# A change to a kernel

A Trainium2 kernel in Tile. Each change is traced through the code before it is run; then its result is given, and at the end why.

## The inputs

From the reference program:

~~~python
D_MODEL = 1024
BATCH = 1
SEQ = 512
DEPTH = 2
DEC_BATCH = 1
DEC_SEQ = 256
PAST_LEN = 128
GRID_W = 64
HEAD_DIM = 64
NA_HEADS = 8
NA_WIDTH = NA_HEADS * HEAD_DIM
NA_WIN_H_MAX = 8
NA_WIN_W = 16
GQA_Q_HEADS = 8
GQA_KV_HEADS = 2
GQA_Q_WIDTH = GQA_Q_HEADS * HEAD_DIM
GQA_KV_WIDTH = GQA_KV_HEADS * HEAD_DIM
ROPE_AXIS_DIM = HEAD_DIM // 2
ROPE_THETA = 10000.0
Q_BLOCK = 128
EPS = 1e-6
IN_SPLITS = (NA_WIDTH, NA_WIDTH, NA_WIDTH, NA_WIDTH,
             GQA_Q_WIDTH, GQA_KV_WIDTH, GQA_KV_WIDTH, GQA_Q_WIDTH,
             D_MODEL, D_MODEL)
D_IN = sum(IN_SPLITS)
kernel_name = "hybrid_natten_gqa_axial_encoder"
_drawn_inputs = setup_inputs
def setup_inputs(seed: int = 0) -> dict:
    key = jax.random.key(seed)
    ks = jax.random.split(key, 16)
    f32 = jnp.float32
    d = D_MODEL
    nrm = lambda k, shape: jax.random.normal(k, shape, dtype=f32)
    return {
        "x_prompt": nrm(ks[0], (BATCH, SEQ, d)),
        "x_sample": nrm(ks[1], (DEC_BATCH, DEC_SEQ, d)),
        "c_prompt": nrm(ks[2], (BATCH, d)),
        "c_sample": nrm(ks[3], (DEC_BATCH, d)),
        "norm_g": 1.0 + 0.02 * nrm(ks[4], (DEPTH, d)),
        "w_ada": nrm(ks[5], (DEPTH, d, 3 * d)) * (0.5 * d ** -0.5),
        "b_ada": 0.01 * nrm(ks[6], (DEPTH, 3 * d)),
        "w_in": nrm(ks[7], (DEPTH, d, D_IN)) * d ** -0.5,
        "b_gate": 0.01 * nrm(ks[8], (DEPTH, 2 * d)),
        "rpb": 0.02 * nrm(ks[9], (DEPTH, NA_HEADS, 2 * NA_WIN_H_MAX - 1, 2 * NA_WIN_W - 1)),
        "q_norm_g": 1.0 + 0.02 * nrm(ks[10], (DEPTH, HEAD_DIM)),
        "k_norm_g": 1.0 + 0.02 * nrm(ks[11], (DEPTH, HEAD_DIM)),
        "w_pa": nrm(ks[12], (DEPTH, NA_WIDTH, d)) * NA_WIDTH ** -0.5,
        "w_pb": nrm(ks[13], (DEPTH, GQA_Q_WIDTH, d)) * GQA_Q_WIDTH ** -0.5,
        "w_out": nrm(ks[14], (DEPTH, d, d)) * d ** -0.5,
        "final_g": 1.0 + 0.02 * nrm(ks[15], (d,)),
    }
def setup_inputs(seed=0):
    import zlib
    import numpy as np
    out = dict(_drawn_inputs(seed))
    spreads = {}
    factors = {'norm_g': 8.0,
     'b_ada': 8.0,
     'b_gate': 8.0,
     'rpb': 8.0,
     'q_norm_g': 8.0,
     'k_norm_g': 8.0,
     'final_g': 2.847}
    for name, (base, spread) in spreads.items():
        noise = np.random.default_rng([zlib.crc32(name.encode()), seed]).standard_normal(out[name].shape)
        drawn = base * np.exp(spread * noise) if base else spread * noise
        out[name] = __import__('jax').numpy.asarray(drawn.astype(out[name].dtype))
    for name, factor in factors.items():
        out[name] = (out[name] * factor).astype(out[name].dtype)
    return out
~~~

## The kernel

This version passes the check below. Parts that the changes do not touch are left out, as marked.

~~~python
from contextlib import ExitStack
import concourse.bass as bass
import concourse.tile as tile
from concourse import mybir
from concourse._compat import with_exitstack
F32 = mybir.dt.float32
F32R = mybir.dt.float32r
BF16 = mybir.dt.bfloat16
I32 = mybir.dt.int32
AF = mybir.ActivationFunctionType
ALU = mybir.AluOpType
AX = mybir.AxisListType
D = 1024
KC = 8
NP = 512
NS = 256
NT = NP + NS
DEPTH = 2
EPS = 1e-6
# ... lines 20 to 22 left out
def trunk(ctx: ExitStack, tc: tile.TileContext, xT, wst, wad, vec, gain, trig, mask, eye, rpb, yT):
    nc = tc.nc
    A, V, G, T, S = nc.scalar, nc.vector, nc.gpsimd, nc.tensor, nc.sync
    const = ctx.enter_context(tc.tile_pool(name="const", bufs=1))
    hidp = ctx.enter_context(tc.tile_pool(name="hidp", bufs=1))
    wp = ctx.enter_context(tc.tile_pool(name="wp", bufs=2))
    vp = ctx.enter_context(tc.tile_pool(name="vp", bufs=2))
    genp = ctx.enter_context(tc.tile_pool(name="genp", bufs=1))
    ppool = ctx.enter_context(tc.tile_pool(name="ppool", bufs=4))
    ptp = ctx.enter_context(tc.tile_pool(name="ptp", bufs=2))
    up = ctx.enter_context(tc.tile_pool(name="up", bufs=1))
    bmp = ctx.enter_context(tc.tile_pool(name="bmp", bufs=2))
    smp = ctx.enter_context(tc.tile_pool(name="smp", bufs=6))
    drp = ctx.enter_context(tc.tile_pool(name="drp", bufs=1, space=bass.MemoryType.DRAM))
    ps_acc = ctx.enter_context(tc.tile_pool(name="ps_acc", bufs=3, space=bass.MemoryType.PSUM))
    ps_s = ctx.enter_context(tc.tile_pool(name="ps_s", bufs=2, space=bass.MemoryType.PSUM))
    ps_t = ctx.enter_context(tc.tile_pool(name="ps_t", bufs=2, space=bass.MemoryType.PSUM))
    ps_o = ctx.enter_context(tc.tile_pool(name="ps_o", bufs=1, space=bass.MemoryType.PSUM))
    ident = const.tile([128, 128], F32, name="ident")
    ones = const.tile([128, 128], F32, name="ones")
    masks = const.tile([128, 4, 256], BF16, name="masks")
# ... lines 44 to 47 left out
    ada_t = {}
# ... lines 49 to 59 left out
    v_fg = vecs[:, 112:120]
    def pitch(ap):
        return ap.ap[0]
    def mm(out, lhsT, rhs, start, stop):
        T.matmul(out=out, lhsT=lhsT, rhs=rhs, start=start, stop=stop, skip_group_check=True)
    free = [f"g{i}" for i in range(NGEN)]
    owner = {}
    def galloc(shape, dtype, name):
        tag = free.pop(0)
        t = genp.tile(shape, dtype, tag=tag, name=name)
        owner[id(t)] = (tag, t)
        return t
    def gfree(t):
        tag, _ = owner.pop(id(t))
        free.append(tag)
    step_no = [0]
    later = {}
# ... lines 77 to 82 stand in the diff
    def defer(k, fn):
        later.setdefault(step_no[0] + k, []).append(fn)
    def run_later():
        for fn in later.pop(step_no[0], []):
            fn()
    def slot_one():
        for fn in slots.pop(0):
            fn()
    def step(fn):
# ... lines 92 to 97 stand in the diff
                credit[0] -= 1.0
                slot_one()
        else:
            credit[0] = 0.0
        if side:
            scredit[0] += srate[0]
# ... lines 104 to 108 left out
    def side_one():
        for fn in side.pop(0):
            fn()
    def flush_later():
        while later:
            step_no[0] += 1
            run_later()
    raws = {}
    wts = {}
    n_half = wst.shape[0]
    loaded = [0]
    def w_load(upto):
        while loaded[0] < min(upto, n_half):
            i = loaded[0]
            r = wp.tile([128, 1024], F32, tag="raw", name="raw")
            S.dma_start(out=r, in_=wst[i])
            raws[i] = r
            loaded[0] += 1
# ... lines 127 to 146 left out
        hi, lo = wts[name]
        r = raws.pop(i)
        rv = r.rearrange("p (k n) -> p k n", k=4)
        h = hi[:, 4 * k:4 * k + 4, :]
        A.activation(out=h, in_=rv, func=AF.Copy)
        V.tensor_sub(out=lo[:, 4 * k:4 * k + 4, :], in0=rv, in1=h.bitcast(F32))
        done_split[0] += 1
        w_load(i + 3)
    def need_split(name):
        a, n = chunk_of[name]
        while done_split[0] < a + n:
            split_one()
    def ahead(name, at):
        a, n = chunk_of[name]
        nxt = a + n
        if done_split[0] <= nxt + 1 and done_split[0] >= nxt and nxt < len(splits):
            nm = splits[nxt][0]
            nn = chunk_of[nm][1]
# ... lines 165 to 205 stand in the diff
        a = smp.tile([128, n], F32, tag=f"na{n}", name="na", bufs=1)
        V.tensor_scalar(out=y.bitcast(I32), in0=x.bitcast(I32), scalar1=1, scalar2=None,
                        op0=ALU.logical_shift_right)
        V.tensor_scalar(out=y.bitcast(I32), in0=y.bitcast(I32), scalar1=-1, scalar2=0x5F3759DF,
                        op0=ALU.mult, op1=ALU.add)
        for _ in range(3):
            V.scalar_tensor_tensor(out=a, in0=y, scalar=-0.5, in1=y, op0=ALU.mult, op1=ALU.mult)
# ... lines 213 to 245 stand in the diff
        key = ("shift", "a", "gate")[sec]
        dst = ada_t[l, key]
        cols, n = ada_cols.pop((l, sec))
        if n == 4:
            V.tensor_add(out=ada_sc, in0=cols[:, :, 0:2], in1=cols[:, :, 2:4])
            src = ada_sc
        else:
            src = cols[:, :, 0:2]
# ... lines 254 to 257 left out
        V.tensor_add(out=ada_sc, in0=src, in1=b)
# ... lines 259 to 265 left out
        A.activation(out=rows[0:n, :], in_=acc[0:n, :], func=AF.Copy)
# ... lines 267 to 274 left out
        V.tensor_copy(out=cols[:, 2 * i:2 * i + 2, 0:n], in_=pt[:, :, 0:n])
        if i == 3:
            ada_fin(l, sec)
    def ada_slots(l, sec, split, alloc, free_, ahead_):
        out = [[] for _ in range(16 + ahead_ + 4)]
        raw = {}
        hl = {}
        cell = {}
# ... lines 283 to 315 left out
        for k in range(16):
# ... lines 317 to 320 left out
            if k % 4 == 3:
                out[k + ahead_ + 1].append(lambda k=k: rows_(k // 4))
                out[k + ahead_ + 2].append(lambda k=k: col_(k // 4))
        return out
    def pool_alloc(kind, shape, dtype):
        if kind == "raw":
            return ppool.tile(shape, dtype, tag="p", name="adaraw")
# ... lines 328 to 356 stand in the diff
                        cur[b] = ps_acc.tile([128, 2, 256], F32, tag="acc", name="acct")
                    i = 2 * b + j // 2
                    for k in range(4 * (j % 2), 4 * (j % 2) + 4):
# ... lines 360 to 382 stand in the diff
                    def f(g=g, m=m, k0=k0, kk=kk):
# ... lines 384 to 406 stand in the diff
        base = v4[:, tiles]
        off = base.offset
# ... lines 409 to 411 left out
        src = acc.rearrange("p t (r e d) -> p (t r) e d", e=2, d=64)
        A.activation(out=hi_o, in_=src, func=AF.Copy)
        V.tensor_sub(out=lo_o, in0=src, in1=hi_o.bitcast(F32))
    def evac_q(Q, hp, src, sl, fold=False, scale=0.125):
# ... lines 416 to 434 left out
        A.activation(out=h, in_=src[p0:p0 + 64], func=AF.Copy)
        A.activation(out=Kh[p1:p1 + 64, sl], in_=src[p0:p0 + 64], func=AF.Copy)
        V.tensor_sub(out=Kl[p0:p0 + 64, sl], in0=src[p0:p0 + 64], in1=h.bitcast(F32))
        V.tensor_sub(out=Kl[p1:p1 + 64, sl], in0=src[p0:p0 + 64], in1=h.bitcast(F32))
    def evac_o(dst, hp, op, o, n):
        p0 = 64 * hp
        p1 = 64 - p0
        tmp = smp.tile([128, NP], F32, tag="otmp", name="otmp", bufs=1)
        A.activation(out=tmp[p0:p0 + 64, 0:n], in_=op[p1:p1 + 64, 0:n], func=AF.Copy, scale=0.5)
        V.scalar_tensor_tensor(out=dst[p0:p0 + 64, o:o + n], in0=op[p0:p0 + 64, 0:n], scalar=0.5,
                               in1=tmp[p0:p0 + 64, 0:n], op0=ALU.mult, op1=ALU.add)
    def evac_pt(t):
        h = ptp.tile([128, 2, 256], F32R, tag="pth", name="pth")
        lo = ptp.tile([128, 2, 256], F32R, tag="ptl", name="ptl")
        A.activation(out=h, in_=t, func=AF.Copy)
        V.tensor_sub(out=lo, in0=t, in1=h.bitcast(F32))
# ... lines 451 to 454 left out
        S.dma_start(out=U[:, 0:473], in_=bass.AP(base.tensor, base.offset + 236, [[15, 16], [1, 8], [1, 473]]))
        S.dma_start(out=U[:, 474:474 + 709], in_=bass.AP(base.tensor, base.offset, [[15, 32], [1, 4], [1, 709]]))
        bm = bmp.tile([128, 4, 256], F32, tag="bm", name="bm")
        pp = pitch(U)
        def pv(kc0, nk):
            return bass.AP(U.tensor, U.offset + 472 - 15 * kc0, [pp, [-15, nk], [-1, 8]])
# ... lines 461 to 469 left out
        G.tensor_copy(out=bm[:, 2, 160:256], in_=masks[:, 2, 160:256])
        add(bm[:, 3, 96:256], masks[:, 3, 96:256], sv(0, 40), 4)
        G.tensor_copy(out=bm[:, 3, 0:96], in_=masks[:, 3, 0:96])
        return bm
    def na_slots(l, h, base, Q, Kh, Kl, v4, dst, on_done, first):
        st = {}
        hp = h % 2
        hi4 = h % 4
        def at(k, fn):
            while len(slots_abs) <= base + k:
                slots_abs.append([])
            slots_abs[base + k].append(fn)
# ... lines 482 to 496 left out
        def bias_max(u):
            sp = st.pop(("s", u))
            P = ppool.tile([128, 2, 256], F32, tag="p", name="p")
            ss = smp.tile([128, 8], F32, tag="ss", name="ss")
            bm = st["bm"]
# ... lines 502 to 505 left out
            st["p", u] = (P, ss)
        def exps(u):
            P, ss = st["p", u]
            for j in range(2):
                A.activation(out=P[:, j, :], in_=P[:, j, :], func=AF.Exp, scale=-1.0,
                             bias=ss[:, j:j + 1], accum_out=ss[:, 2 + j:3 + j])
# ... lines 512 to 520 stand in the diff
            t = ps_t.tile([128, 2, 256], F32, tag="t", name="tp")
            if w == 2:
                for b in range(2):
                    for j in range(2):
                        T.transpose(t[:, b, 128 * j:128 * j + 128], p_of(4 + j, b), ident)
            else:
                for q in range(2):
                    blk = 2 * w + q
                    if blk in (0, 3):
                        src = p_of(0, 0 if blk == 0 else 1)
                        o = t[:, q, :]
                        T.transpose(bass.AP(o.tensor, o.offset, [pitch(o), [192, 2], [1, 64]]), src, ident)
                        T.transpose(t[:, q, 64:192], p_of(1 if blk == 0 else 3, 0 if blk == 0 else 1), ident)
                    else:
                        T.transpose(t[:, q, 0:128], p_of(blk, 1), ident)
                        T.transpose(t[:, q, 128:256], p_of(blk + 1, 0), ident)
            st["t", w] = t
        def ev(w):
            st["pt", w] = evac_pt(st.pop(("t", w)))
# ... lines 540 to 564 left out
        for u in range(3):
            at(u, lambda u=u: scores(u))
            at(u + 1, lambda u=u: bias_max(u))
            at(u + 2, lambda u=u: exps(u))
            at(u + 3, lambda u=u: norm(u))
        at(3, on_done)
        at(6, lambda: trans(0))
# ... lines 572 to 583 stand in the diff
        vi = 2 * (h // 4) + hp
        def at(k, fn):
            while len(slots_abs) <= base + k:
                slots_abs.append([])
            slots_abs[base + k].append(fn)
# ... lines 589 to 602 left out
            ss = smp.tile([128, 8], F32, tag="ss", name="gss")
# ... lines 604 to 609 left out
        def exps(i):
            sp, ss = st["s", i]
            P = ppool.tile([128, 512], F32, tag="p", name="gp")
            if i < 4:
                A.activation(out=P, in_=sp, func=AF.Exp, bias=ss[:, 0:1], accum_out=ss[:, 2:3])
            else:
                for j in range(2):
                    A.activation(out=P[:, 256 * j:256 * j + 256], in_=sp[:, 256 * j:256 * j + 256], func=AF.Exp,
                                 bias=ss[:, j:j + 1], accum_out=ss[:, 2 + j:3 + j])
            st["p", i] = P
        def norm(i):
            _, ss = st.pop(("s", i))
            P = st["p", i]
# ... lines 623 to 631 stand in the diff
                for j in range(2):
                    if half < 2:
                        b = 2 * w + q
                        src = st["p", 2 * half + j][:, 128 * b:128 * b + 128]
                    else:
                        src = st["p", 4][:, 256 * j + 128 * q:256 * j + 128 * q + 128]
                    T.transpose(t[:, q, 128 * j:128 * j + 128], src, ident)
            st["t", half, w] = t
        def ev(half, w):
            st["pt", half, w] = evac_pt(st.pop(("t", half, w)))
        def pv(half):
            o = ps_o.tile([128, NP], F32, tag="o", name="go")
            nb = 4 if half < 2 else 2
            n = 0
            for b in range(nb):
                for pt in st["pt", half, b // 2]:
                    mm(o[:, 0:256], vg[:, (b if half < 2 else 4 + b), vi, :], pt[:, b % 2, :], n == 0, n == 2 * nb - 1)
                    n += 1
# ... lines 650 to 677 stand in the diff
        n = len(slots_abs) if upto is None else min(upto, len(slots_abs))
        while pushed[0] < n:
            slots.append(slots_abs[pushed[0]])
            pushed[0] += 1
    pushed = [0]
    order = []
    for l in range(DEPTH):
        order += [("va", l, 0), ("va", l, 1)]
        order += [("pair", l, p) for p in range(4)]
        order += [("qb", l, 0), ("qb", l, 1), ("kvb", l)]
        order += [("za", l, 0), ("za", l, 1)]
        for i in range(4):
            order += [("ga", l, i), ("pa", l, i)]
# ... lines 691 to 697 stand in the diff
    todo = list(order)
    def nxt(name):
        assert todo.pop(0) == name, name
    with tc.manual_schedule():
        A.dma_start(out=vecs, in_=vec)
# ... lines 703 to 711 stand in the diff
        V.tensor_scalar(out=cs, in0=u, scalar1=0.5, scalar2=None, op0=ALU.mult)
        c4 = cst[:, 0:32].rearrange("p (k f) -> p k f", f=4)
        csv = cs.rearrange("p (k g) -> p k g", g=2)
# ... lines 715 to 722 stand in the diff
            start[i + 16] += sl
        k = 0
# ... lines 725 to 757 stand in the diff
            slot_base = 0
            for p in range(4):
                nxt(("pair", l, p))
                Qs = [galloc([128, NT], F32R, "Q") for _ in range(2)]
                Khs = [galloc([128, NT], F32R, "Kh") for _ in range(2)]
                Kls = [galloc([128, NT], F32R, "Kl") for _ in range(2)]
# ... lines 764 to 788 left out
            for w in range(2):
                tb = galloc([128, 6, 2, 64], F32, "tab")
                for s in range(2):
                    V.tensor_mul(out=tb[:, :, s, :], in0=tr[:, :, s, :],
                                 in1=gn[:, 2 * w + s].unsqueeze(1).to_broadcast([128, 6, 64]))
                tabs.append(tb)
            gfree(gn)
            gfree(tr)
            GQ = [None] * 8
# ... lines 798 to 827 stand in the diff
                V.tensor_scalar(out=ss, in0=ss, scalar1=1.0 / 64, scalar2=EPS, op0=ALU.mult, op1=ALU.add)
# ... lines 829 to 840 stand in the diff
                cell = {}
                token_chunk(("qb", l, i), lambda b, acc: rope_evac(4, tabs[0], cell, b, acc))
                def fin():
                    cell["o"] = rope_finish(4, cell)
# ... lines 845 to 950 left out
            merged = {}
            rate[0] = len(slots) / 60.0
            for br, (gk, pk) in enumerate((("ga", "pa"), ("gb", "pb"))):
                if br == 1:
                    while slots:
                        slot_one()
                    rate[0] = 1.0
# ... lines 958 to 964 stand in the diff
                    nxt((gk, l, i))
                    ths = {}
                    def gev(m, g, ps, i=i, ths=ths):
                        c, n = RNG[g]
# ... lines 969 to 971 left out
                        A.activation(out=ths[m][:, c:c + n], in_=ps, func=AF.Tanh, scale=0.5,
                                     bias=bgh[:, bc:bc + 1])
                    feat_chunk((gk, l, i), hid, KC, gev)
                    nxt((pk, l, i))
                    def yev(m, g, ps, i=i, ths=ths):
# ... lines 977 to 981 left out
                        if g == 1:
                            if br == 0:
                                mrg[k] = t
                            else:
                                def fin():
# ... lines 987 to 997 stand in the diff
                                    gfree(t)
                                    merged[k] = (hi, lo)
                                defer(1 + m, fin)
                    feat_chunk((pk, l, i), oaz, 4, yev)
                flush_later()
# ... lines 1003 to 1054 stand in the diff
    f = np.float32
    g = {k: np.asarray(v) for k, v in inputs.items()}
    def to_T(x, rows):
        cols = x.shape[0] // rows
        return x.reshape(rows, cols, D).transpose(1, 0, 2).reshape(rows * cols, D).T
    xT = np.concatenate([to_T(g["x_prompt"][0], 8), to_T(g["x_sample"][0], 4)], axis=1)
    w_in, w_ada = g["w_in"], g["w_ada"]
    offs = np.cumsum([0, 512, 512, 512, 512, 512, 128, 128, 512, 1024, 1024])
    qa, ka, va, za, qb, kb, vb, zb, ga, gb = [slice(offs[i], offs[i + 1]) for i in range(10)]
# ... lines 1064 to 1070 left out
    def cols(w, sl, i, n=256):
        return w[:, sl][:, n * i:n * i + n]
    st = []
    for l in range(DEPTH):
# ... lines 1075 to 1088 left out
            st += halves(cols(w, zb, i))
        for i in range(4):
            st += halves(cols(w, gb, i))
# ... lines 1092 to 1097 stand in the diff
        return v.reshape(-1, 128).T
    c = np.stack([g["c_prompt"][0], g["c_sample"][0]])
    cT = c.reshape(2, 8, 128).transpose(2, 1, 0).reshape(128, 16)
    vec = np.concatenate(
        [cT] + [col(g["norm_g"][l]) for l in range(DEPTH)] + [col(g["b_ada"][l]) for l in range(DEPTH)]
# ... lines 1103 to 1115 left out
    NEG = -1e30
    mask = np.full((128, 4, 256), NEG, dtype=f)
# ... lines 1118 to 1130 left out
    mask = mask.astype(ml_dtypes.bfloat16)
# ... lines 1132 to 1138 left out
def kernel(**inputs):
# ... lines 1140 to 1144 left out
    args = [
        nc.dram_tensor(f"in_{n}", arrays[n].shape, mybir.dt.from_np(arrays[n].dtype), kind="ExternalInput").ap()
        for n in _INS
    ]
    args.append(nc.dram_tensor("out_y", (D, NT), F32, kind="ExternalOutput").ap())
# ... lines 1150 to 1157 left out
~~~

## The check

Each version is built for the chip and then run in the instruction-level simulator with its race detector on. The run must end, and the outputs must be finite and agree with the reference within bounds. A version can fail by a data race, a semaphore race, a deadlock, NaN or inf, wrong values, a read of memory that it has not written, or a refusal by the build. The simulator fills memory that was never written with NaN and refuses most reads of bytes that still belong to an earlier tile. Tile gives a tile its slot at its first write; tiles of one tag take their slots in the order in which the code first writes them, while other ready work may be reordered; a deadlock over slots is found when the kernel is built. The race detector takes semaphore waits and drains, with what follows from them, as order. Queue order serves between TensorE's matmuls and transposes, except in the row-tile case below; on another engine it does not order a compute instruction's write after an earlier compute instruction's read, whatever the distance. It also counts as data races, when nothing orders them, two engines on one PSUM bank and 32-partition quadrant, reads included; two matmuls from different row tiles of one tiling mode into one bank and quadrant; and two Pool instructions in which different Q7 cores both read or both write the same 16 partitions, the cores being counted from each operand's start partition. A wait on an engine's compute instruction covers its earlier compute instructions. Most reads of SBUF or PSUM bytes last written under another tensor's name are refused, padding included.

## Change 1, to the kernel above

~~~diff
--- before.py
+++ after.py
@@ -77,6 +77,7 @@
     slots = []
     credit = [0.0]
     rate = [1.0]
+    chain = []
     side = []
     scredit = [0.0]
     srate = [0.5]
@@ -92,6 +93,9 @@
         fn()
         step_no[0] += 1
         run_later()
+        if chain:
+            for g_ in chain.pop(0):
+                g_()
         if slots:
             credit[0] += rate[0]
             while credit[0] >= 1.0 and slots:
@@ -165,41 +169,64 @@
             if done_split[0] < nxt + nn:
                 split_one()
     hid = {}
-    def make_hid(l, xs):
-        rb = rms_bc(xs)
-        pend = []
+    RNG = ((0, NP), (NP, NS))
+    def hid_k(l, g, k, x, rb, st):
+        o, n = RNG[g]
+        hi = hidp.tile([128, n], F32R, tag=f"hh{g}{k}", name=f"hh{g}{k}")
+        lo = hidp.tile([128, n], F32R, tag=f"hl{g}{k}", name=f"hl{g}{k}")
+        t1 = galloc([128, n], F32, "t1")
+        V.scalar_tensor_tensor(out=t1, in0=x, scalar=ada_t[l, "a"][:, k, g:g + 1],
+                               in1=rb, op0=ALU.mult, op1=ALU.mult)
+        A.activation(out=hi, in_=t1, func=AF.Identity, bias=ada_t[l, "shift"][:, k, g:g + 1])
+        hid[g, k] = (hi, lo)
+        st[k] = t1
+    def hid_lo(l, g, k, st):
+        t1 = st.pop(k)
+        hi, lo = hid[g, k]
+        V.scalar_tensor_tensor(out=lo, in0=t1, scalar=ada_t[l, "shift"][:, k, g:g + 1],
+                               in1=hi.bitcast(F32), op0=ALU.add, op1=ALU.subtract)
+        gfree(t1)
+    def hid_chain(l, g, xs):
+        cell = {}
+        st = {}
+        out = rms_chain(g, cell)
+        for k in range(KC + 1):
+            p = []
+            if k < KC:
+                p.append(lambda k=k: hid_k(l, g, k, xs[g][k], cell["rb"], st))
+            if k:
+                p.append(lambda k=k: hid_lo(l, g, k - 1, st))
+            out.append(p)
+        return out
+    def out_chain(g, xs):
+        cell = {}
+        o, n = RNG[g]
+        out = rms_chain(g, cell)
+        def piece(k):
+            y = galloc([128, n], F32, "y")
+            V.scalar_tensor_tensor(out=y, in0=xs[g][k], scalar=v_fg[:, k:k + 1],
+                                   in1=cell["rb"], op0=ALU.mult, op1=ALU.mult)
+            S.dma_start(out=yT[128 * k:128 * k + 128, o:o + n], in_=y)
+            gfree(y)
         for k in range(KC):
-            x = xs[k]
-            hi = hidp.tile([128, NT], F32R, tag=f"hh{k}", name=f"hh{k}")
-            lo = hidp.tile([128, NT], F32R, tag=f"hl{k}", name=f"hl{k}")
-            t1 = galloc([128, NT], F32, "t1")
-            for g, (o, n) in enumerate(((0, NP), (NP, NS))):
-                V.scalar_tensor_tensor(
-                    out=t1[:, o:o + n], in0=x[:, o:o + n], scalar=ada_t[l, "a"][:, k, g:g + 1],
-                    in1=rb[g], op0=ALU.mult, op1=ALU.mult)
-                A.activation(out=hi[:, o:o + n], in_=t1[:, o:o + n], func=AF.Identity,
-                             bias=ada_t[l, "shift"][:, k, g:g + 1])
-            pend.append((k, t1, hi, lo))
-            if len(pend) > 1:
-                hid_lo(l, *pend.pop(0))
-            hid[k] = (hi, lo)
-        hid_lo(l, *pend.pop(0))
-    def hid_lo(l, k, t1, hi, lo):
-        for g, (o, n) in enumerate(((0, NP), (NP, NS))):
-            V.scalar_tensor_tensor(
-                out=lo[:, o:o + n], in0=t1[:, o:o + n], scalar=ada_t[l, "shift"][:, k, g:g + 1],
-                in1=hi[:, o:o + n].bitcast(F32), op0=ALU.add, op1=ALU.subtract)
-        gfree(t1)
-    sq_state = {}
-    def sumsq_add(k, x):
+            out.append([lambda k=k: piece(k)])
+        return out
+    def x_tiles(name):
+        xp = [vp.tile([128, 4, NP], F32, tag="v", name=name) for _ in range(2)]
+        xq = [galloc([128, 3, NS], F32, name + "s") for _ in range(3)]
+        return {0: [xp[k // 4][:, k % 4, :] for k in range(KC)],
+                1: [xq[k // 3][:, k % 3, :] for k in range(KC)]}, xq
+    ssq = {}
+    def sumsq_add(k, x, g):
+        o, n = RNG[g]
         if k == 0:
-            a = galloc([128, NT], F32, "ssq")
-            sq_state["a"] = a
+            a = galloc([128, n], F32, "ssq")
+            ssq[g] = a
             A.activation(out=a, in_=x, func=AF.Square)
         else:
-            q = galloc([128, NT], F32, "sq")
+            q = galloc([128, n], F32, "sq")
             A.activation(out=q, in_=x, func=AF.Square)
-            V.tensor_add(out=sq_state["a"], in0=sq_state["a"], in1=q)
+            V.tensor_add(out=ssq[g], in0=ssq[g], in1=q)
             gfree(q)
     def newton(x, n):
         y = smp.tile([128, n], F32, tag=f"ny{n}", name="ny", bufs=1)
@@ -213,33 +240,27 @@
             V.tensor_mul(out=a, in0=a, in1=x)
             V.scalar_tensor_tensor(out=y, in0=a, scalar=1.5, in1=y, op0=ALU.add, op1=ALU.mult)
         return y
-    fill = []
-    def filler(n):
-        for _ in range(n):
-            if fill:
-                for fn in fill.pop(0):
-                    fn()
-    def rms_bc(xs):
-        acc = sq_state.pop("a")
-        filler(3)
-        ps = ps_t.tile([128, 6], F32, tag="t", name="ssps")
-        for i in range(6):
-            mm(ps[:, i:i + 1], acc[:, 128 * i:128 * i + 128], ones[:, 0:1], i == 0, i == 5)
-        filler(5)
-        ms = smp.tile([128, 6], F32, tag="ms", name="ms")
-        V.tensor_scalar(out=ms, in0=ps, scalar1=1.0 / D, scalar2=EPS, op0=ALU.mult, op1=ALU.add)
-        gfree(acc)
-        r = newton(ms, 6)
-        dg = galloc([128, 6, 128], F32, "dg")
-        rb = [ps_s.tile([128, NP], F32, tag="s", name="rbp"), ps_s.tile([128, NS], F32, tag="s", name="rbs")]
-        V.tensor_mul(out=dg, in0=ident.unsqueeze(1).to_broadcast([128, 6, 128]),
-                     in1=r.unsqueeze(2).to_broadcast([128, 6, 128]))
-        filler(3)
-        for i in range(6):
-            o = rb[0][:, 128 * i:128 * i + 128] if i < 4 else rb[1][:, 128 * i - 512:128 * i - 384]
-            mm(o, ones, dg[:, i, :], i in (0, 4), i in (3, 5))
-        gfree(dg)
-        return rb
+    def rms_chain(g, cell):
+        o, n = RNG[g]
+        nt = n // 128
+        def a_():
+            acc = ssq.pop(g)
+            ps = ps_t.tile([128, nt], F32, tag="t", name="ssps")
+            for i in range(nt):
+                mm(ps[:, i:i + 1], acc[:, 128 * i:128 * i + 128], ones[:, 0:1], i == 0, i == nt - 1)
+            gfree(acc)
+            cell["ps"] = ps
+        def b_():
+            ms = smp.tile([128, nt], F32, tag="ms", name="ms")
+            V.tensor_scalar(out=ms, in0=cell["ps"], scalar1=1.0 / D, scalar2=EPS, op0=ALU.mult, op1=ALU.add)
+            cell["r"] = newton(ms, nt)
+        def c_():
+            rb = ps_s.tile([128, n], F32, tag="s", name="rb")
+            r = cell["r"]
+            for i in range(nt):
+                mm(rb[:, 128 * i:128 * i + 128], r[:, i:i + 1].to_broadcast([128, 128]), ident, i == 0, i == nt - 1)
+            cell["rb"] = rb
+        return [[a_], [b_], [c_]]
     ada_idx = {}
     ada_cols = {}
     def ada_fin(l, sec):
@@ -328,29 +349,33 @@
         return ptp.tile(shape, dtype, tag="pth" if kind == "hi" else "ptl", name="adasplit")
     def gen_alloc(kind, shape, dtype):
         return galloc(shape, dtype, "ada" + kind)
-    def token_chunk(name, evac, kouter=False):
+    def token_chunk(name, evac, banks=(0, 1, 2), kouter=False, keep=False):
         need_split(name)
-        hi, lo = wts.pop(name)
+        hi, lo = wts[name]
+        if not keep:
+            wts.pop(name)
         def mms(out, i, k, st):
-            hh, hl = hid[k]
+            hh, hl = hid[i // 4, k]
+            i = i % 4
             sl = slice(128 * i, 128 * i + 128)
             mm(out, hh[:, sl], hi[:, k, :], st, False)
             mm(out, hh[:, sl], lo[:, k, :], False, False)
             mm(out, hl[:, sl], hi[:, k, :], False, k == KC - 1)
         if kouter:
-            accs = [ps_acc.tile([128, 2, 256], F32, tag="acc", name="acct") for _ in range(3)]
+            accs = {b: ps_acc.tile([128, 2, 256], F32, tag="acc", name="acct") for b in banks}
             for k in range(KC):
                 def f(k=k):
-                    for i in range(6):
-                        mms(accs[i // 2][:, i % 2, :], i, k, k == 0 and i % 2 == 0)
-                        if k == KC - 1 and i % 2 == 1:
-                            evac(i // 2, accs[i // 2])
+                    for b in banks:
+                        for j in range(2):
+                            mms(accs[b][:, j, :], 2 * b + j, k, k == 0 and j == 0)
+                        if k == KC - 1:
+                            evac(b, accs[b])
                     if k in (2, 4):
                         ahead(name, k)
                 step(f)
             return
         cur = {}
-        for b in range(3):
+        for b in banks:
             for j in range(4):
                 def f(b=b, j=j):
                     if j == 0:
@@ -360,23 +385,29 @@
                         mms(cur[b][:, j // 2, :], i, k, k == 0 and j == 0)
                     if j == 3:
                         defer(2, lambda: evac(b, cur[b]))
-                    if b == 0 and j == 2 or b == 1 and j == 1:
+                    if b == banks[0] and j == 2 or b == banks[1 % len(banks)] and j == (1 if len(banks) > 1 else 3):
                         ahead(name, j)
                 step(f)
-    def feat_chunk(name, src, nk, evac, ksteps=2):
+    def feat_chunk(name, src, nk, evac, ksteps=2, groups=(0, 1), keep=False, sep=False):
         need_split(name)
-        hi, lo = wts.pop(name)
+        hi, lo = wts[name]
+        if not keep:
+            wts.pop(name)
         cur = {}
         per = ksteps
         def mms(out, m, g, k, st):
-            xh, xl = src[k]
-            sl = slice(0, NP) if g == 0 else slice(NP, NT)
+            if src is hid:
+                xh, xl = hid[g, k]
+                sl = slice(0, RNG[g][1])
+            else:
+                xh, xl = src[k]
+                sl = slice(0, NP) if g == 0 else slice(NP, NT)
             ms = slice(128 * m, 128 * m + 128)
             mm(out, hi[:, k, ms], xh[:, sl], st, False)
             mm(out, hi[:, k, ms], xl[:, sl], False, False)
             mm(out, lo[:, k, ms], xh[:, sl], False, k == nk - 1)
         cnt = [0]
-        for g in range(2):
+        for g in groups:
             for m in range(2):
                 kk = per * (1 + g)
                 for k0 in range(0, nk, kk):
@@ -384,23 +415,26 @@
                         if k0 == 0:
                             if g == 0:
                                 cur[m, 0] = ps_acc.tile([128, NP], F32, tag="acc", name="accp")
+                            elif sep:
+                                cur[m, 1] = ps_acc.tile([128, NS], F32, tag="acc", name="accs")
                             elif m == 0:
                                 s_ = ps_acc.tile([128, 2, NS], F32, tag="acc", name="accs")
                                 cur[0, 1] = s_[:, 0, :]
                                 cur[1, 1] = s_[:, 1, :]
                         for k in range(k0, k0 + kk):
-                            mms(cur[m, g], m, g, k, k == 0 and (g == 0 or m == 0))
+                            mms(cur[m, g], m, g, k, k == 0 and (g == 0 or sep or m == 0))
                         if k0 + kk == nk:
                             if g == 0:
                                 defer(2, lambda: evac(m, 0, cur[m, 0]))
+                            elif sep:
+                                defer(2 if m == 0 else 1, lambda: evac(m, 1, cur[m, 1]))
                             elif m == 1:
                                 defer(2, lambda: evac(0, 1, cur[0, 1]))
                                 defer(2, lambda: evac(1, 1, cur[1, 1]))
                         cnt[0] += 1
-                        if cnt[0] in (3, 6):
+                        if not (keep and name[2] == 3) and cnt[0] in ((3, 6) if len(groups) == 2 else (3, 5) if groups[0] == 0 else (2, 3)):
                             ahead(name, k0)
                     step(f)
-    RNG = ((0, NP), (NP, NS))
     def evac_v(v4, b, acc):
         tiles = slice(2 * b, 2 * b + 2)
         vv = v4[:, tiles].rearrange("p t (r e) (u d) -> p (t r) (e u) d", e=2, u=2)
@@ -512,9 +546,7 @@
         def norm(u):
             P, ss = st["p", u]
             V.reciprocal(out=ss[:, 4:6], in_=ss[:, 2:4])
-            for j in range(2):
-                V.tensor_scalar(out=P[:, j, :], in0=P[:, j, :], scalar1=ss[:, 4 + j:5 + j], scalar2=None,
-                                op0=ALU.mult)
+            G.tensor_mul(out=P, in0=P, in1=ss[:, 4:6].unsqueeze(2).to_broadcast([128, 2, 256]))
         def p_of(i, b):
             return st["p", i // 2][0][:, i % 2, 128 * b:128 * b + 128]
         def trans(w):
@@ -572,12 +604,12 @@
         at(7, lambda: ev(0))
         at(7, lambda: trans(1))
         at(8, lambda: ev(1))
-        at(9, pv_p)
-        at(9, lambda: trans(2))
-        at(10, lambda: evac_o(dst, hp, st.pop("o"), 0, NP))
-        at(10, lambda: ev(2))
-        at(12, pv_s)
-        at(13, lambda: evac_o(dst, hp, st.pop("o"), NP, NS))
+        at(10, pv_p)
+        at(10, lambda: trans(2))
+        at(11, lambda: evac_o(dst, hp, st.pop("o"), 0, NP))
+        at(11, lambda: ev(2))
+        at(13, pv_s)
+        at(14, lambda: evac_o(dst, hp, st.pop("o"), NP, NS))
     def gqa_slots(base, h, Q, Kh, Kl, vg, dst, on_done):
         st = {}
         hp = h % 2
@@ -623,9 +655,8 @@
             n = 1 if i < 4 else 2
             w = 512 // n
             V.reciprocal(out=ss[:, 4:4 + n], in_=ss[:, 2:2 + n])
-            for j in range(n):
-                V.tensor_scalar(out=P[:, w * j:w * j + w], in0=P[:, w * j:w * j + w],
-                                scalar1=ss[:, 4 + j:5 + j], scalar2=None, op0=ALU.mult)
+            pv_ = P.rearrange("p (a b) -> p a b", a=n)
+            G.tensor_mul(out=pv_, in0=pv_, in1=ss[:, 4:4 + n].unsqueeze(2).to_broadcast([128, n, w]))
         def trans(half, w):
             t = ps_t.tile([128, 2, 256], F32, tag="t", name="gtp")
             for q in range(2):
@@ -650,28 +681,28 @@
             st["o", half] = o
         def ov(half):
             evac_o(dst, hp, st.pop(("o", half)), 256 * half, 256)
-        for i, k in enumerate((0, 1, 2, 3, 8)):
+        for i, k in enumerate((0, 2, 4, 6, 8)):
             at(k, lambda i=i: scores(i))
             at(k + 1, lambda i=i: rowmax(i))
             at(k + 2, lambda i=i: exps(i))
             at(k + 3, lambda i=i: norm(i))
-        at(10, on_done)
-        at(6, lambda: trans(0, 0))
-        at(7, lambda: ev(0, 0))
-        at(7, lambda: trans(0, 1))
-        at(8, lambda: ev(0, 1))
-        at(9, lambda: pv(0))
-        at(10, lambda: ov(0))
-        at(9, lambda: trans(1, 0))
-        at(10, lambda: ev(1, 0))
-        at(10, lambda: trans(1, 1))
-        at(11, lambda: ev(1, 1))
-        at(13, lambda: pv(1))
-        at(14, lambda: ov(1))
-        at(13, lambda: trans(2, 0))
-        at(14, lambda: ev(2, 0))
-        at(16, lambda: pv(2))
-        at(17, lambda: ov(2))
+        at(9, on_done)
+        at(7, lambda: trans(0, 0))
+        at(8, lambda: ev(0, 0))
+        at(8, lambda: trans(0, 1))
+        at(9, lambda: ev(0, 1))
+        at(11, lambda: pv(0))
+        at(12, lambda: ov(0))
+        at(11, lambda: trans(1, 0))
+        at(12, lambda: ev(1, 0))
+        at(12, lambda: trans(1, 1))
+        at(13, lambda: ev(1, 1))
+        at(15, lambda: pv(1))
+        at(16, lambda: ov(1))
+        at(15, lambda: trans(2, 0))
+        at(16, lambda: ev(2, 0))
+        at(18, lambda: pv(2))
+        at(19, lambda: ov(2))
     bms = {}
     slots_abs = []
     def push_slots(upto=None):
@@ -691,7 +722,7 @@
         order += [("zb", l, 0), ("zb", l, 1)]
         for i in range(4):
             order += [("gb", l, i), ("pb", l, i)]
-        order += [("wo", l, i) for i in range(4)]
+        order += [("wo", l, i) for i in range(4)] + [("wor", l, i) for i in range(2)]
     for nm in order:
         plan_chunk(nm, 1 if nm[0] in ("pa", "pb") else 2)
     assert pos[0] == n_half, (pos[0], n_half)
@@ -703,9 +734,10 @@
         A.dma_start(out=ident, in_=eye)
         V.memset(ones, 1.0)
         V.memset(cst.bitcast(F32), 0.0)
-        xs_tiles = [vp.tile([128, 4, NT], F32, tag="v", name="x0") for _ in range(2)]
-        xs = [xs_tiles[k // 4][:, k % 4, :] for k in range(KC)]
-        A.dma_start(out=masks, in_=mask)
+        xs, x_s = x_tiles("x0")
+        for i in range(2):
+            for k in range(4 * i, 4 * i + 4):
+                A.dma_start(out=xs[0][k], in_=xT[128 * k:128 * k + 128, 0:NP])
         th, u, cs = csil[:, 0], csil[:, 1], csil[:, 2]
         A.activation(out=th, in_=v_c(), func=AF.Tanh, scale=0.5)
         V.scalar_tensor_tensor(out=u, in0=th, scalar=1.0, in1=v_c(), op0=ALU.add, op1=ALU.mult)
@@ -715,8 +747,8 @@
         V.tensor_copy(out=c4[:, :, 0:2], in_=csv)
         V.tensor_sub(out=c4[:, :, 2:4], in0=csv, in1=c4[:, :, 0:2].bitcast(F32))
         V.tensor_scalar(out=bgh, in0=vecs[:, 80:112], scalar1=0.5, scalar2=None, op0=ALU.mult)
-        start = ada_slots(0, 1, False, gen_alloc, gfree, 8)
-        more = ada_slots(0, 0, False, gen_alloc, gfree, 8)
+        start = ada_slots(0, 1, True, gen_alloc, gfree, 6)
+        more = ada_slots(0, 0, True, gen_alloc, gfree, 6)
         for i, sl in enumerate(more):
             while len(start) <= i + 16:
                 start.append([])
@@ -725,33 +757,49 @@
         for i, sl in enumerate(start):
             for fn in sl:
                 fn()
-            if i == 4:
-                A.dma_start(out=xs_tiles[0], in_=xT[0:512].rearrange("(k p) n -> p k n", p=128))
-            if i == 12:
-                A.dma_start(out=xs_tiles[1], in_=xT[512:1024].rearrange("(k p) n -> p k n", p=128))
-            if i >= 14 and i % 2 == 0 and k < KC:
-                sumsq_add(k, xs[k])
+            if i >= 4 and i % 2 == 0 and k < KC:
+                sumsq_add(k, xs[0][k], 0)
                 k += 1
+        w_load(2)
+        for k in range(KC):
+            A.dma_start(out=xs[1][k], in_=xT[128 * k:128 * k + 128, NP:NT])
+        A.dma_start(out=masks, in_=mask)
+        need_split(("va", 0, 0))
+        hc = hid_chain(0, 0, xs)
+        for sl in hc[0:5]:
+            for fn in sl:
+                fn()
+        chain.extend(hc[5:])
         side.extend(ada_slots(0, 2, True, pool_alloc, lambda t: None, 3))
+        srate[0] = 0.7
         xd = None
         for l in range(DEPTH):
-            w_load(1)
-            need_split(("va", l, 0))
-            make_hid(l, xs)
-            while fill:
-                filler(1)
             v4s = {}
-            def va(i, kouter):
+            def va(i):
                 nxt(("va", l, i))
                 cell = {}
                 def evv(b, acc):
                     if not cell:
                         cell[0] = vp.tile([128, 6, 4, 128], F32R, tag="v", name="v4")
+                        v4s[i] = cell[0]
                     evac_v(cell[0], b, acc)
-                token_chunk(("va", l, i), evv, kouter)
-                v4s[i] = cell[0]
-            va(0, True)
-            va(1, False)
+                return evv
+            e0 = va(0)
+            if l == 0:
+                token_chunk(("va", l, 0), e0, banks=(0, 1), kouter=True, keep=True)
+                for k in range(KC):
+                    sumsq_add(k, xs[1][k], 1)
+                for sl in hid_chain(0, 1, xs):
+                    for fn in sl:
+                        fn()
+            else:
+                token_chunk(("va", l, 0), e0, banks=(0, 1), keep=True)
+            for t_ in x_s:
+                gfree(t_)
+            token_chunk(("va", l, 0), e0, banks=(2,))
+            e1 = va(1)
+            token_chunk(("va", l, 1), e1)
+            flush_later()
             oa = {}
             slots_abs.clear()
             pushed[0] = 0
@@ -798,30 +846,22 @@
             GK = []
             def rope_evac(nh, tab, cell, b, acc):
                 w = 64 * nh
-                src = acc[:, :, 0:w].rearrange("p t (h d) -> p t h d", d=64)
+                src = acc[:, :, 0:w]
                 if not cell:
-                    cell["r"] = [galloc([128, 3, 256], F32, "rr") for _ in range(2 if nh == 4 else 1)]
+                    cell["r"] = [galloc([128, 2, w], F32, "rr") for _ in range(3)]
                     cell["ss"] = smp.tile([128, 6, nh], F32, tag=f"qss{nh}", name="qss", bufs=2)
-                r, ss = cell["r"], cell["ss"]
-                t1 = galloc([128, 2, nh, 64], F32, "rt1")
-                t2 = galloc([128, 2, nh, 64], F32, "rt2")
+                r, ss = cell["r"][b], cell["ss"]
                 sq = galloc([128, 2, nh, 64], F32, "rsq")
-                A.activation(out=sq, in_=src, func=AF.Square)
-                for j in range(2):
-                    i = 2 * b + j
-                    cb = tab[:, i, 0, :].unsqueeze(1).to_broadcast([128, nh, 64])
-                    V.tensor_mul(out=t1[:, j], in0=src[:, j], in1=cb)
-                    for e in range(2):
-                        sb = tab[:, i, 1, 32 * e:32 * e + 32].unsqueeze(1).to_broadcast([128, nh, 32])
-                        V.tensor_mul(out=t2[:, j, :, 32 * e:32 * e + 32], in0=src[:, j, :, 32 - 32 * e:64 - 32 * e],
-                                     in1=sb)
-                    per = 256 // w * 3
-                    dst = r[i // 3][:, i % 3, :] if nh == 4 else r[0][:, i // 2, w * (i % 2):w * (i % 2) + w]
-                    G.tensor_add(out=dst, in0=t1[:, j].rearrange("p h d -> p (h d)"),
-                                 in1=t2[:, j].rearrange("p h d -> p (h d)"))
+                A.activation(out=sq, in_=src.rearrange("p t (h d) -> p t h d", d=64), func=AF.Square)
+                A.activation(out=r, in_=src, func=AF.Copy)
                 V.tensor_reduce(out=ss[:, 2 * b:2 * b + 2, :], in_=sq, axis=AX.X, op=ALU.add)
-                gfree(t1)
-                gfree(t2)
+                rv = r.rearrange("p t (h d) -> p t h d", d=64)
+                for e in range(2):
+                    sb = tab[:, 2 * b:2 * b + 2, 1, 32 * e:32 * e + 32].unsqueeze(2).to_broadcast([128, 2, nh, 32])
+                    G.tensor_mul(out=sq[:, :, :, 32 * e:32 * e + 32], in0=rv[:, :, :, 32 - 32 * e:64 - 32 * e], in1=sb)
+                cb = tab[:, 2 * b:2 * b + 2, 0, :].unsqueeze(2).to_broadcast([128, 2, nh, 64])
+                G.tensor_mul(out=rv, in0=rv, in1=cb)
+                G.tensor_add(out=rv, in0=rv, in1=sq)
                 gfree(sq)
             def rope_finish(nh, cell):
                 r, ss = cell["r"], cell["ss"]
@@ -829,12 +869,10 @@
                 y = newton(ss.rearrange("p t h -> p (t h)"), 6 * nh)
                 yv = y.rearrange("p (t h) -> p t h", h=nh)
                 out = []
-                for i in range(6):
-                    w = 64 * nh
-                    dst = r[i // 3][:, i % 3, :] if nh == 4 else r[0][:, i // 2, w * (i % 2):w * (i % 2) + w]
-                    dv = dst.rearrange("p (h d) -> p h d", d=64)
-                    V.tensor_mul(out=dv, in0=dv, in1=yv[:, i, :].unsqueeze(2).to_broadcast([128, nh, 64]))
-                    out.append(dst)
+                for b in range(3):
+                    rv = r[b].rearrange("p t (h d) -> p t h d", d=64)
+                    V.tensor_mul(out=rv, in0=rv, in1=yv[:, 2 * b:2 * b + 2, :].unsqueeze(3).to_broadcast([128, 2, nh, 64]))
+                    out += [r[b][:, 0, :], r[b][:, 1, :]]
                 return out
             def qb(i):
                 nxt(("qb", l, i))
@@ -958,7 +996,7 @@
                     oaz = {}
                     zchunk("zb", ob, None)
                     if l + 1 < DEPTH:
-                        for s_ in (1, 0):
+                        for s_ in (1, 0, 2):
                             side.extend(ada_slots(l + 1, s_, True, pool_alloc, lambda t: None, 3))
                         srate[0] = len(side) / 100.0
                 for i in range(4):
@@ -987,11 +1025,14 @@
                                     a = mrg.pop(k)
                                     G.tensor_add(out=t, in0=t, in1=a)
                                     gfree(a)
-                                    if k >= 6:
-                                        hi = hidp.tile([128, NT], F32R, tag=f"hh{k}", name="mh")
-                                        lo = hidp.tile([128, NT], F32R, tag=f"hl{k}", name="ml")
+                                    if k == 6:
+                                        hi = bmp.tile([128, NT], F32R, tag="bm", name="mh")
+                                        lo = bmp.tile([128, NT], F32R, tag="bm", name="ml")
                                     else:
-                                        hi = galloc([128, NT], F32R, "mh")
+                                        if k == 7:
+                                            hi = up.tile([128, NT], F32R, tag="u", name="mh")
+                                        else:
+                                            hi = galloc([128, NT], F32R, "mh")
                                         lo = galloc([128, NT], F32R, "ml")
                                     A.activation(out=hi, in_=t, func=AF.Copy)
                                     V.tensor_sub(out=lo, in0=t, in1=hi.bitcast(F32))
@@ -1003,52 +1044,58 @@
                 for hi, lo in oaz.values():
                     gfree(hi)
                     gfree(lo)
-            xn_tiles = [vp.tile([128, 4, NT], F32, tag="v", name="xn") for _ in range(2)]
-            xn = [xn_tiles[k // 4][:, k % 4, :] for k in range(KC)]
+            xn, x_s = x_tiles("xn")
             xdn = drp.tile([D, NT], F32, name=f"xd{l}")
             xsrc = xT if l == 0 else xd
             res = {}
-            def ld(k):
-                if k < KC:
-                    res[k] = galloc([128, NT], F32, "res")
-                    S.dma_start(out=res[k], in_=xsrc[128 * k:128 * k + 128, :])
+            seq = [(k, 0) for k in range(KC)] + [(k, 1) for k in (4, 5, 6, 7, 0, 1, 2, 3)]
+            pos_of = {kg: (n if n < KC else n - KC) for n, kg in enumerate(seq)}
+            def ld(n):
+                if n < len(seq):
+                    k, g = seq[n]
+                    c, w = RNG[g]
+                    res[k, g] = galloc([128, w], F32, "res")
+                    S.dma_start(out=res[k, g], in_=xsrc[128 * k:128 * k + 128, c:c + w])
             ld(0)
             ld(1)
+            def wev(m, g, ps, i):
+                c, n = RNG[g]
+                k = 2 * i + m
+                V.scalar_tensor_tensor(out=xn[g][k], in0=ps, scalar=ada_t[l, "gate"][:, k, g:g + 1],
+                                       in1=res[k, g], op0=ALU.mult, op1=ALU.add)
+                gfree(res.pop((k, g)))
+                sumsq_add(pos_of[k, g], xn[g][k], g)
+                if l + 1 < DEPTH:
+                    S.dma_start(out=xdn[128 * k:128 * k + 128, c:c + n], in_=xn[g][k])
+                ld(pos_of[k, g] + 2 + 8 * g)
             for i in range(4):
                 nxt(("wo", l, i))
-                def wev(m, g, ps, i=i):
-                    c, n = RNG[g]
-                    k = 2 * i + m
-                    V.scalar_tensor_tensor(out=xn[k][:, c:c + n], in0=ps, scalar=ada_t[l, "gate"][:, k, g:g + 1],
-                                           in1=res[k][:, c:c + n], op0=ALU.mult, op1=ALU.add)
-                    if g == 1:
-                        gfree(res.pop(k))
-                        sumsq_add(k, xn[k])
-                        if l + 1 < DEPTH:
-                            S.dma_start(out=xdn[128 * k:128 * k + 128, :], in_=xn[k])
-                        ld(k + 2)
-                feat_chunk(("wo", l, i), merged, KC, wev)
+                feat_chunk(("wo", l, i), merged, KC, lambda m, g, ps, i=i: wev(m, g, ps, i), groups=(0,),
+                           keep=i >= 2)
+            def post_p():
+                chain.extend(hid_chain(l + 1, 0, xn) if l + 1 < DEPTH else out_chain(0, xn))
+            defer(3, post_p)
+            for i in (2, 3, 0, 1):
+                nm = ("wo" if i >= 2 else "wor", l, i)
+                if i < 2:
+                    nxt(nm)
+                feat_chunk(nm, merged, KC, lambda m, g, ps, i=i: wev(m, g, ps, i), groups=(1,), sep=True)
+            while side:
+                side_one()
             flush_later()
+            while chain:
+                for fn in chain.pop(0):
+                    fn()
             for k, (hi, lo) in merged.items():
                 if k < 6:
                     gfree(hi)
+                if k != 6:
                     gfree(lo)
-            while side:
-                side_one()
-            if l + 1 < DEPTH:
-                fill.extend(ada_slots(l + 1, 2, False, gen_alloc, gfree, 10))
-                for _ in range(10):
-                    filler(1)
             xs = xn
             xd = xdn
-        rb = rms_bc(xs)
-        for k in range(KC):
-            y = galloc([128, NT], F32, "y")
-            for g, (c, n) in enumerate(RNG):
-                V.scalar_tensor_tensor(out=y[:, c:c + n], in0=xs[k][:, c:c + n], scalar=v_fg[:, k:k + 1],
-                                       in1=rb[g], op0=ALU.mult, op1=ALU.mult)
-            S.dma_start(out=yT[128 * k:128 * k + 128, :], in_=y)
-            gfree(y)
+            for sl in (hid_chain(l + 1, 1, xn) if l + 1 < DEPTH else out_chain(1, xn)):
+                for fn in sl:
+                    fn()
 def _layout(inputs):
     import ml_dtypes
     import numpy as np
@@ -1092,6 +1139,7 @@
             st += halves(g["w_pb"][l][:, 256 * i:256 * i + 256])
         for i in range(4):
             st += halves(g["w_out"][l][:, 256 * i:256 * i + 256])
+        st += st[-8:-4]
     wst = np.stack(st)
     wad = w_ada.reshape(DEPTH, 4, 2, 128, 3, 4, 256).transpose(0, 4, 5, 1, 3, 2, 6).reshape(DEPTH, 3, 16, 128, 2, 256)
     def col(v):
~~~

### Trace

1. Hunks in order.
- `chain` list, popped once per `step`, after `run_later`.
- `hid` is keyed by (g,k), with tags `hh{g}{k}` and `hl{g}{k}`. x splits into two `vp` tiles plus three gen tiles, and `ssq` is kept per group.
- `rms_chain` replaces `rms_bc`; the diagonal goes away and the matmul takes a broadcast of `r` against `ident`.
- `token_chunk` and `feat_chunk` gain `banks`, `groups`, `keep` and `sep`.
- NA and GQA `norm` go to Pool, and the slot tables shift.
- `order` gains `wor`. The prologue uses split ada and early sums; va0 runs in two parts.
- Rope is rewritten with three `rr` tiles. The side list takes sections 1, 0, 2.
- Merged k=6 goes to tag `bm`, and k=7 to `u` plus a gen tile.
- The wo loop runs group 0, then group 1. `_layout` appends `st[-8:-4]`.

2. First hidden chain. `hid_chain` has 3+9=12 entries. `hc[0:5]` runs a, b, c, k=0, then k=1 with lo 0. Seven entries remain. The kouter step k reads `hid[0,k]` hi and lo. Step 0 needs lo 0, which is done. After step 0 the pop makes k=2 and lo 1, so step 1 finds both. After step 3 the pop makes k=5 and lo 4, as step 4 needs. After step 6 the pop is lo 7, and step 7 reads it. The margin is exact and holds. `evac` at step 7 first writes `v4` in a `v` slot, and every `hid_k` read of `xs[0]` was issued by the end of step 5.

3. Group 1 at l=0: `sumsq_add(k, xs[1][k], 1)`, then the whole chain, then `gfree(x_s)`, then banks=(2,). There i is 4 and 5, so `hid[1,k]` with `i % 4` 0 and 1, columns 0:256 of a 256-wide tile. For l=1, `x_s` is layer 0's, last read by `hid_chain(l+1, 1, xn)` at the end of the previous trip, so the free comes after it.

4. The rms matmul. `lhsT=r[:, i:i+1].to_broadcast([128,128])`, `rhs=ident` gives out[m,n] = sum_k r[k]·I[k,n] = r[n], the value `dg` gave. Both operands are SBUF F32. Start is set only at i=0; the other 128-column pieces find their bits clear and overwrite, as the Trainium skill's PSUM page describes. The 512 columns fill one bank.

5. Weight order. `wp` holds two chunks. wo2 g0 (keep) splits wo3 at cnt 3 and 5 into the slot of wo1, already popped. wo3 g0 is barred from `ahead` by `keep and name[2] == 3`; without that, wor0 would wait for wo2, whose readers come later. In wo2 g1, `done_split` is nxt+2, so `ahead` does nothing. wo3 g1 has four steps with cnt 2 and 3, and puts wor0 into the freed slot. ("kvb", l) goes through `token_chunk`, so `name[2]` is not evaluated there. `st[-8:-4]` is wo0 and wo1, four halves, matching two `wor` chunks of two.

6. Residual positions. `seq` 0..7 is (k,0); 8..15 is k=4,5,6,7,0,1,2,3 of group 1. Group 0 pos 6 loads 8=(4,1), pos 7 loads 9=(5,1), group 1 pos 0 loads 10=(6,1), and pos 7 asks for 17 and gets nothing. Evacuation under `sep` runs m=0 after the next step and m=1 in its own step, so order is k=4,5 and so on; pos 0 creates `ssq[1]`.

7. Does `post_p` run too early? With s the step number after wo3 g0, the last group 0 `wev` runs at s+1 and `post_p` at s+3. Sixteen steps follow s; the chain uses twelve from s+3, ending at s+14. It reads `ada_t[l+1,"a"]` and `"shift"`. Side has 3·23=69 entries at 0.69 per step. Steps before s are 48 (gb) + 24 (pb) + 32 (wo g0) = 104, enough for all 69; sections 1 and 0 need only about 67. It also overwrites `hh0k`, whose gb readers are issued.

8. Merged tiles. k=6 takes both `bm` slots (3072 B in 4096 B), after attention has drained through `while slots: slot_one()`. k=7 takes `u`, if U carries that tag; U's line is left out, though U is at least 1183 words wide. Frees: hi for k<6, lo for k≠6, exactly the gen ones. Gen tiles in wo: 12+1+3, two or three res, two sums, one square, two t1, about 22. The gb phase already reaches 24 with oaz 8, merged 12 and the rest, so this is no new peak there.

9. Rope. `sb` becomes [128,2,nh,32] and `cb` [128,2,nh,64], three free dims each. All Pool operands are SBUF because `r` was copied by ACT first; PSUM is not touched by Pool. The half-swap products read `rv` before `rv` is overwritten, and `tensor_reduce` takes `sq` before Pool rewrites it. Tile tracks both orders. The outputs `r[b][:, 0, :]` and `[:, 1, :]` are tokens 2b and 2b+1, right width. Three `rr` rather than two or one raises live gen tiles by up to three, against two temporaries fewer; NGEN and the code that frees them are left out.

10. GQA table. P is written at 2,4,6,8,10. At 8: P0..P3, four of four buffers; trans(0,1) at 8 releases P0 and P1. The head spacing is left out; the old table, with two `s` banks and scores at S and S+1 beside 8..10, forces S≥9. At S=9: P0' at 11 beside P2,P3,P4 is four; P2' at 15 follows trans(2,0). The `o` bank: 11-12, 15-16, 18-19, next at 20. `pth`: ev(2) at 16, ev' at 17, and ev' at 18 follows pv(2). It fits. `on_done` at 9 follows scores(4) at 8.

11. NA table. `pv_p` at 10 frees before `ev(2)` at 11, `pv_s` at 13. At the tightest spacing P allows (5), ev'(1) at 13 follows `pv_s`, and `o` is next used at 15. The Pool `norm` multiplies SBUF P by a broadcast of `ss[:, 4:6]`, same values. Whether za consumes `oa` after the evac one slot later lies in left-out lines.

12. `v4s[i]` is now set inside the deferred evac; `flush_later()` comes before its users. The prologue's 42 ada slots all run, and sums at i=4..18 cover eight k.

13. Weighing: no printed line fails. The riskiest new access is the chain's production of `hid[0,k]` one step ahead of its matmul, closed by the seven remaining entries of `hc[5:]`. What remains is gen-slot count in rope and the unseen slot spacing. The forecast is a pass.

Verdict before the run: it passes the check (chance of passing: 80 in 100).

### Result

The version passed the check.

## Why change 1 passed

A near version deadlocked:

~~~text
DeadlockException: Deadlock detected!
Tile adaraw_916 (needed by I-917, InstDMACopy from kernel.py::302) is waiting for a slot of tag 'p' of pool 'ppool' (bufs=4); all of that tag's slots are held by adaraw_698, adaraw_727, adaraw_767, adaraw_882.
Tile v4_748 (needed by I-749, InstActivation from kernel.py::442) is waiting for a slot of tag 'v' of pool 'vp' (bufs=2); all of that tag's slots are held by x0_119, x0_120.
If the tiles on a line above must be live at the same time, raise bufs= for their tag or give some of them another tag.
  line 1194, in kernel: with tile.TileContext(nc) as tc:
~~~

From that version to this one (the hunks that bear on the fault; 4 others are left out):

~~~diff
--- before.py
+++ after.py
@@ -176,5 +176,5 @@
         lo = hidp.tile([128, n], F32R, tag=f"hl{g}{k}", name=f"hl{g}{k}")
         t1 = galloc([128, n], F32, "t1")
-        V.scalar_tensor_tensor(out=t1, in0=x[:, o:o + n], scalar=ada_t[l, "a"][:, k, g:g + 1],
+        V.scalar_tensor_tensor(out=t1, in0=x, scalar=ada_t[l, "a"][:, k, g:g + 1],
                                in1=rb, op0=ALU.mult, op1=ALU.mult)
         A.activation(out=hi, in_=t1, func=AF.Identity, bias=ada_t[l, "shift"][:, k, g:g + 1])
@@ -194,5 +194,5 @@
             p = []
             if k < KC:
-                p.append(lambda k=k: hid_k(l, g, k, xs[k], cell["rb"], st))
+                p.append(lambda k=k: hid_k(l, g, k, xs[g][k], cell["rb"], st))
             if k:
                 p.append(lambda k=k: hid_lo(l, g, k - 1, st))
@@ -212,4 +212,9 @@
             out.append([lambda k=k: piece(k)])
         return out
+    def x_tiles(name):
+        xp = [vp.tile([128, 4, NP], F32, tag="v", name=name) for _ in range(2)]
+        xq = [galloc([128, 3, NS], F32, name + "s") for _ in range(3)]
+        return {0: [xp[k // 4][:, k % 4, :] for k in range(KC)],
+                1: [xq[k // 3][:, k % 3, :] for k in range(KC)]}, xq
     ssq = {}
     def sumsq_add(k, x, g):
@@ -218,8 +223,8 @@
             a = galloc([128, n], F32, "ssq")
             ssq[g] = a
-            A.activation(out=a, in_=x[:, o:o + n], func=AF.Square)
+            A.activation(out=a, in_=x, func=AF.Square)
         else:
             q = galloc([128, n], F32, "sq")
-            A.activation(out=q, in_=x[:, o:o + n], func=AF.Square)
+            A.activation(out=q, in_=x, func=AF.Square)
             V.tensor_add(out=ssq[g], in0=ssq[g], in1=q)
             gfree(q)
@@ -730,9 +735,8 @@
         V.memset(ones, 1.0)
         V.memset(cst.bitcast(F32), 0.0)
-        xs_tiles = [vp.tile([128, 4, NT], F32, tag="v", name="x0") for _ in range(2)]
-        xs = [xs_tiles[k // 4][:, k % 4, :] for k in range(KC)]
+        xs, x_s = x_tiles("x0")
         for i in range(2):
-            A.dma_start(out=xs_tiles[i][:, :, 0:NP],
-                        in_=xT[512 * i:512 * i + 512, 0:NP].rearrange("(k p) n -> p k n", p=128))
+            for k in range(4 * i, 4 * i + 4):
+                A.dma_start(out=xs[0][k], in_=xT[128 * k:128 * k + 128, 0:NP])
         th, u, cs = csil[:, 0], csil[:, 1], csil[:, 2]
         A.activation(out=th, in_=v_c(), func=AF.Tanh, scale=0.5)
@@ -755,10 +759,9 @@
                 fn()
             if i >= 4 and i % 2 == 0 and k < KC:
-                sumsq_add(k, xs[k], 0)
+                sumsq_add(k, xs[0][k], 0)
                 k += 1
         w_load(2)
-        for i in range(2):
-            A.dma_start(out=xs_tiles[i][:, :, NP:NT],
-                        in_=xT[512 * i:512 * i + 512, NP:NT].rearrange("(k p) n -> p k n", p=128))
+        for k in range(KC):
+            A.dma_start(out=xs[1][k], in_=xT[128 * k:128 * k + 128, NP:NT])
         A.dma_start(out=masks, in_=mask)
         need_split(("va", 0, 0))
@@ -786,5 +789,5 @@
                 token_chunk(("va", l, 0), e0, banks=(0, 1), kouter=True, keep=True)
                 for k in range(KC):
-                    sumsq_add(k, xs[k], 1)
+                    sumsq_add(k, xs[1][k], 1)
                 for sl in hid_chain(0, 1, xs):
                     for fn in sl:
@@ -792,4 +795,6 @@
             else:
                 token_chunk(("va", l, 0), e0, banks=(0, 1), keep=True)
+            for t_ in x_s:
+                gfree(t_)
             token_chunk(("va", l, 0), e0, banks=(2,))
             e1 = va(1)
~~~

`vp` has two "v" slots. In the layer 0 prologue both hold x, and `token_chunk(("va", l, 0), e0, banks=(0, 1), kouter=True, keep=True)` calls `evac` inside its k=7 step, where the ACT copy in `evac_v` first writes `v4`. Every read of at least one of the two `vp` x tiles must therefore come earlier in the code. `x_tiles` ensures this: `xp` holds only prompt columns, and `xq` puts the sample columns in gen tiles. The last `hid_k` read of `xs[0]` is issued after step 5, and `x_s` is freed only after `hid_chain(0, 1, xs)`.

The near version kept all NT columns in the two "v" tiles. Its `sumsq_add(k, xs[k], 1)` and `hid_chain(0, 1, xs)` read them after the `v4` evacuation. The message shows this: `v4_748`, needed by I-749 (InstActivation), waits while `x0_119` and `x0_120` hold both slots. The Square reads that would help release them follow that activation in ACT's program order. The `adaraw_916` line likely follows from the same stall.

The deciding rule is slot release before a new tile's first write, from the check's statement and the message. For the rest, the build and simulator pass; a chip run is not run.

The trace in hindsight. The forecast was right. Step 2 decided it: it tied the first write of `v4` to a `v` slot and showed the `xs[0]` reads issued by the end of step 5. Step 3 ordered the group 1 reads and frees but did not say that gen storage for them is what frees the `v` slots; step 13 named the `hid` margin instead.
Step 8 is false in "about 22": its own list, 12+1+3, two or three res, two sums, one square, two t1, adds to 23 or 24.
Steps 8, 9, 10 and 11 leaned on left-out lines: U's tag, NGEN, the head spacing, the za consumer. The pass settles those doubts for the build and the check.

To carry over. When a stage is split so that part of an input is read later, check that no new tile of the same tag is first written between the two parts while the old tiles fill every slot.
